# A change to a kernel

A Trainium2 kernel in raw Bass. Each change is traced through the code before it is run; then its result is given, and at the end why.

## The inputs

From the reference program:

~~~python
D_MODEL = 1024
BATCH = 1
SEQ = 256
DEPTH = 1
ATT_Q_HEADS = 8
ATT_KV_HEADS = 2
ATT_HEAD_DIM = 64
WINDOW = 128
ATT_BLOCK = 128
GLA_HEADS = 4
GLA_DK = 64
GLA_DV = 128
GLA_GATE_RANK = 16
GLA_GATE_NORMALIZER = 16.0
GLA_CHUNK = 64
N_EXPERTS = 32
TOP_K = 4
D_EXPERT = 1024
SWIGLU_LIMIT = 7.0
SWIGLU_ALPHA = 1.702
MOE_BLOCK = 128
NORM_EPS = 1e-6
ATT_WIDTH = ATT_Q_HEADS * ATT_HEAD_DIM
ATT_KV_WIDTH = ATT_KV_HEADS * ATT_HEAD_DIM
GLA_K_WIDTH = GLA_HEADS * GLA_DK
GLA_V_WIDTH = GLA_HEADS * GLA_DV
MIX_WIDTH = ATT_WIDTH + GLA_V_WIDTH
IN_SPLITS = (ATT_WIDTH, ATT_KV_WIDTH, ATT_KV_WIDTH, GLA_K_WIDTH, GLA_K_WIDTH, GLA_V_WIDTH, GLA_V_WIDTH, GLA_GATE_RANK)
IN_WIDTH = 2 * ATT_WIDTH + 2 * ATT_KV_WIDTH + 2 * GLA_K_WIDTH + 2 * GLA_V_WIDTH + GLA_GATE_RANK - ATT_WIDTH
HEAD_DIM = 64
NSA_HEADS = 4
NSA_W = NSA_HEADS * HEAD_DIM
NSA_CMP_LEN = 32
NSA_CMP_STRIDE = 16
NSA_CMP_HIDDEN = 256
NSA_SEL_BLOCK = 64
NSA_TOPN = 16
NSA_WINDOW = 512
MOBA_HEADS = 4
BIG = 1e9
def setup_inputs(seed=0):
    out = dict(first_inputs(seed))
    for name, value in second_inputs(seed + 1).items():
        if name != "x":
            out[name + "_2"] = value
    for name, value in third_inputs(seed + 2).items():
        if name != "x":
            out[name + "_3"] = value
    return out
def setup_inputs(seed=0):
    import zlib
    import numpy as np
    out = dict(_drawn_inputs(seed))
    spreads = {}
    factors = {'g_post_mix': 2.821,
     'g_post_ffn': 5.619,
     'sinks': 3.042,
     'b_mlp1': 4.62,
     'b_mlp2': 5.574,
     'c_3': 8.0,
     'w_ada_3': 8.0,
     'b_ada_3': 8.0,
     'norm1_3': 8.0,
     'norm2_3': 8.0,
     'w_in_3': 8.0,
     'w_ret_o_3': 8.0,
     'q_norm_3': 8.0,
     'kv_norm_3': 8.0,
     'w_uq_3': 8.0,
     'w_ukv_3': 8.0,
     'w_mla_o_3': 8.0,
     'w_out_3': 8.0,
     'w_grp_3': 8.0,
     'b_grp_3': 64.0,
     'w_exp_3': 8.0,
     'b_exp_3': 64.0,
     'w1_3': 8.0,
     'w3_3': 8.0,
     'w2_3': 8.0,
     'final_norm_3': 7.933}
    for name, (base, spread) in spreads.items():
        noise = np.random.default_rng([zlib.crc32(name.encode()), seed]).standard_normal(out[name].shape)
        drawn = base * np.exp(spread * noise) if base else spread * noise
        out[name] = __import__('jax').numpy.asarray(drawn.astype(out[name].dtype))
    for name, factor in factors.items():
        out[name] = (out[name] * factor).astype(out[name].dtype)
    return out
~~~

## The kernel

This version passes the check below. Parts that the changes do not touch are left out, as marked.

~~~python
from contextlib import ExitStack
import numpy as np
import concourse.bass as bass
from concourse import mybir
F32 = mybir.dt.float32
ALU = mybir.AluOpType
ACT = mybir.ActivationFunctionType
AX = mybir.AxisListType
P = 128
S = 256
NT = S // P
D = 1024
KT = D // P
E1, F1 = 32, 1024
TOP1 = 4
E3, F3, G3, PG3 = 32, 256, 4, 8
# ... lines 17 to 20 left out
SLOTS = 3
SLAB = 4096
BANK = 512
PBANKS = 3
NEG = -1.0e30
FLOOR = -1.0e20
C1 = 64
# ... lines 28 to 33 stand in the diff
BLK, PART = 16, 4
NBLK, NPART = S // BLK, BLK // PART
STAGES = [
    ("ada1a", [2] * 4, 0), ("rel", [], 1), ("h1T", [], 4), ("in1", [2, 3, 2, 2, 2], 0), ("gate1", [], 1), ("flip", [], 5),
    ("ada1b", [2] * 8, 0), ("mix1T", [], 4), ("out1", [2, 2], 0), ("h2T", [], 4), ("route1", [], 1), ("gates1T", [], 1), ("rank1", [], 1),
# ... lines 39 to 43 left out
    ("mlaT", [], 4), ("mlao", [2, 2], 0), ("mergeT", [], 4), ("out3", [2, 2], 0),
    ("u2T", [], 4), ("route3", [], 1), ("rank3", [], 1),
]
def product_plan():
    first, end, first_slab, release, product, slab = {}, {}, {}, [], 0, 0
    for name, per_slab, extra in STAGES:
        first[name], first_slab[name] = product, slab
# ... lines 51 to 55 left out
        end[name] = product
    return first, end, first_slab, release
def constants():
# ... lines 59 to 77 left out
    before = np.broadcast_to((e[None, :] < e[:, None]).reshape(1, -1), (P, 1024))
# ... lines 79 to 98 left out
def landed_plan():
    at, out = [0] * SLOTS, []
# ... lines 101 to 105 left out
def build(nc, I, out, rel_scratch, dbg=None):
    first, end, first_slab, release = product_plan()
    landed = landed_plan()
    with ExitStack() as ctx:
        def sb(name, shape):
            return ctx.enter_context(nc.sbuf_tensor(name, shape, F32))
        def sem(name):
            return ctx.enter_context(nc.semaphore(name))
        ring = sb("ring", [P, SLOTS, SLAB])
        X = sb("X", [P, NT, D])
        H = sb("H", [P, NT, D])
# ... lines 117 to 128 left out
        ident = sb("ident", [P, P])
# ... lines 130 to 135 left out
        work = ctx.enter_context(nc.sbuf_tensor("work", [P, ROUNDS3 + 1], mybir.dt.int32))
# ... lines 137 to 142 left out
        scr = sb("scr", [P, 13312])
        ps = ctx.enter_context(nc.psum_tensor("ps", [P, 8, BANK], F32))
        def shaped(v, shape):
            names = "abcd"[:len(shape)]
            if len(shape) == 1:
                return v
            return v.rearrange(f"p ({' '.join(names)}) -> p {' '.join(names)}",
                               **{k: s for k, s in zip(names, shape)})
        def carve(base, *shape):
            n = int(np.prod(shape))
            assert base + n <= 13312, (base, shape)
            return shaped(scr[:, base:base + n], shape)
# ... lines 155 to 158 left out
        iota = rows[:, 1792:1792 + C]
# ... lines 160 to 173 left out
        slab_landed = [sem(f"slab_landed{i}") for i in range(SLOTS)]
        product_ready, product_free = sem("product_ready"), sem("product_free")
        consts_landed, first_landed = sem("consts_landed"), sem("first_landed")
        vec_landed = [sem(f"vec_landed{i}") for i in range(GVSLOTS)]
        vec_used = sem("vec_used")
        zeros_ready = sem("zeros_ready")
        rel_stored, rel_landed = sem("rel_stored"), sem("rel_landed")
        moe1_params_landed = sem("moe1_params_landed")
        block2_params_landed, tables_landed, before_landed = sem("block2_params"), sem("tables"), sem("before_landed")
        x_landed, stored = sem("x_landed"), sem("stored")
        dve_step, act_step = sem("dve_step"), sem("act_step")
        var_ready, std_ready = sem("var_ready"), sem("std_ready")
        cond_ready, h1_ready, abs_ready, glog_ready, loglog_ready = (sem(n) for n in (
            "cond_ready", "h1_ready", "abs_ready", "glog_ready", "loglog_ready"))
        mix_ready, h2_ready, route_shift, route_exp, gates_ready = (sem(n) for n in (
            "mix_ready", "h2_ready", "route_shift", "route_exp", "gates_ready"))
        m1 = {n: sem("m1_" + n) for n in (
            "listed", "pick", "pick_back", "gather", "gather_read", "back", "back_read", "up_read", "glu", "sig", "hidden", "turn",
            "turn_read", "down", "down_read", "scatter", "sum", "sum_read", "step")}
# ... lines 193 to 201 stand in the diff
            "y2_ready", "relu_ready", "x2_ready", "u1_ready", "cq_ready", "rope_ready"))
        ret_scores, ret_decayed, ret_out, ret_copied, ret_ready, mlarope_ready = (sem(n) for n in (
            "ret_scores", "ret_decayed", "ret_out", "ret_copied", "ret_ready", "mlarope_ready"))
        ret_gated, merge_ready, u2_ready, final_ready, mla_ready, convsilu_ready = (sem(n) for n in (
            "ret_gated", "merge_ready", "u2_ready", "final_ready", "mla_ready", "convsilu_ready"))
        att = {n: sem("att_" + n) for n in (
            "scores", "scores_read", "shift", "probs", "turned", "turned_copied", "out", "out_read", "sink")}
        lin = {n: sem("lin_" + n) for n in (
# ... lines 210 to 213 left out
        ada_bias, ada_quarters = scr[0:6 * D // P, 6144:6144 + P], carve(6272, P)
# ... lines 215 to 234 left out
        cmp1, cmp2, before = carve(9664, 32, 32), carve(10688, 32, 32), carve(11776, 32, 32)
        SEL, PROD = carve(9216, PASSES, E1), carve(10752, PASSES, E1)
        m1_slabs = [shaped(ring[:, j, :], (KT, BANK)) for j in range(3)] + [
# ... lines 238 to 263 left out
        RV, RG = carve(4096, NT, D), carve(6144, NT, D)
        RTMP = carve(8192, 2, 4, S)
        RT = carve(8192, 4, 2, S)
        CQ, CKV, KPE = carve(10240, NT, 384), carve(11008, NT, S), carve(11520, 2, S)
        CQT, CKVT = carve(12032, 3, S), carve(12800, 2, S)
        MG1, MG2 = carve(0, NT, D), MOD[:, 0:2, :]
        QNT, QPE, KNT, VV = carve(0, 8, S), carve(2048, 2, 4, S), carve(4096, 8, S), carve(9472, NT, D)
# ... lines 271 to 283 stand in the diff
            units.append((kind, tile, group, nk, width))
        for t in range(NT):
            for grp in range(2):
                unit("window", t, grp, P * (t + 1), 64)
# ... lines 288 to 322 left out
        def kpn(ap):
            return ap.rearrange("(k p) n -> p k n", p=P)
        def slot(s, k, n, off=0):
            return shaped(ring[:, s % SLOTS, off:off + k * n], (k, n))
        n_first, n_consts = 4, 28
        @block.sync
        def _(sp):
            at = [0]
            def slab():
                s = at[0]
                at[0] += 1
                if s >= SLOTS:
                    sp.wait_ge(product_ready, release[s - SLOTS])
                return s
            def load(s, dst, src):
                sp.dma_start(dst, src).then_inc(slab_landed[s % SLOTS], 16)
# ... lines 339 to 342 left out
            with nc.allow_non_contiguous_dma("short vectors"):
                for dst, src in ((cvec[:, 0, :], I["c"][0].rearrange("(p k) -> p k", k=KT)),
                                 (cvec[:, 1, :], I["c_3"][0].rearrange("(p k) -> p k", k=KT)),
                                 (ada_bias, I["b_ada"][0].rearrange("(n c) -> n c", c=P)), (ident[:, :], I["c_ident"])):
                    sp.dma_start(dst, src).then_inc(first_landed, 16)
            sp.dma_start(X[:, :, :], I["x"][0].rearrange("(a p) n -> p a n", p=P)).then_inc(x_landed, 16)
# ... lines 349 to 355 left out
            def expert_slab(e, j):
                cols_ = slice(BANK * j, BANK * (j + 1))
                sp.dma_start(b1row[32 * j:32 * j + 1, :], I["b_mlp1"][0][e:e + 1, cols_] if isinstance(e, int)
                             else I["b_mlp1"][0][bass.ds(e, 1), cols_]).then_inc(m1_landed[j], 16)
                sp.dma_start(m1_slabs[j], kpn(I["w_mlp1"][0][e][:, cols_])).then_inc(m1_landed[j], 16)
            sp.wait_ge(product_ready, end["out1"])
            for j in range(3):
                expert_slab(0, j)
            sp.wait_ge(h2_ready, 1)
            expert_slab(0, 3)
            sp.wait_ge(m1["listed"], 1)
            with sp.Fori(1, E1) as e:
                through = sp.value_load(work[0:1, bass.ds(e + (THROUGH - 1), 1)], min_val=1, max_val=PASSES)
                for j in range(4):
                    sp.wait_ge(m1_up[j // 2], through)
                    expert_slab(e, j)
            n_passes = sp.value_load(work[0:1, 0:1], min_val=E1, max_val=PASSES)
            sp.wait_ge(m1_up[1], n_passes)
# ... lines 374 to 392 left out
            for grp in range(2):
                s = slab()
                load(s, slot(s, 3, 768), kpn(I["w_uq_3"][0][:, 768 * grp:768 * (grp + 1)]))
                pe_cols = kpn(I["w_uq_3"][0]).rearrange("p k (h c) -> p k h c", h=8)
                for half in range(2):
                    dst = shaped(ring[:, s % SLOTS, 2304:3072], (3, 4, 64))[:, :, :, 32 * half:32 * half + 32]
# ... lines 399 to 401 left out
            s = slab()
            load(s, slot(s, 2, 2048), kpn(I["w_ukv_3"][0]))
            column_slabs(I["w_mla_o_3"][0], [0, 512, 1024])
            column_slabs(I["w_out_3"][0], [0, 512, 1024])
# ... lines 406 to 424 stand in the diff
        @block.gpsimd
        def _(pool):
            n = [0]
            def const(dst, src):
# ... lines 429 to 477 left out
            pool.dma_start(BIASR, bass.AP(rs.tensor, 0, [[1, P], [BANK, 8], [1, S]])).then_inc(rel_landed, 16)
# ... lines 479 to 486 left out
            pool.dma_start(before, I["c_before"].rearrange("p (a b) -> p a b", a=32)).then_inc(moe1_params_landed, 16)
            vector(4)
            vector(5)
            def expert_slab(e, j):
                pool.dma_start(m1_slabs[j], kpn(I["w_mlp2"][0][e][:, BANK * (j - 4):BANK * (j - 3)])).then_inc(m1_landed[j], 16)
# ... lines 492 to 494 left out
            with pool.Fori(1, E1) as e:
                through = pool.value_load(work[0:1, bass.ds(e + (THROUGH - 1), 1)], min_val=1, max_val=PASSES)
                pool.wait_ge(m1["down"], through)
                for j in (4, 5):
                    expert_slab(e, j)
            pool.wait_ge(m1["sum"], 1)
            pool.dma_start(cw2, I["nsa_cmp_w2_2"][0].rearrange("a (c p) n -> p a c n", p=P)).then_inc(block2_params_landed, 16)
            pool.dma_start(pww, kpn(I["conv_pw_w_2"][0])).then_inc(block2_params_landed, 16)
# ... lines 503 to 514 left out
        def _(pe):
# ... lines 516 to 521 left out
            def close(mm):
                mm.then_inc(product_ready, 1)
                done[0] += 1
            def weights(s):
                pe.wait_ge(slab_landed[s % SLOTS], landed[s])
            def mm_k(o, lhs, rhs, nk, begin=True, end=True):
                for k in range(nk):
                    mm = pe.matmul(o, lhs(k), rhs(k), start=begin and k == 0, stop=end and k == nk - 1)
                return mm
            def turn(src, dst_k=None):
# ... lines 532 to 568 left out
            def modulation(name, j, i):
                at = i - (4 if name == "ada1b" else 0)
# ... lines 571 to 699 left out
            w2 = slot(s + 2, KT, BANK)
# ... lines 701 to 749 left out
            def sum_bank(a, half):
                return ps[:, 4 + 2 * a + half, :]
# ... lines 752 to 755 left out
            def gather(n):
                pe.wait_ge(m1["pick"], n + 1)
                if not (isinstance(n, int) and n == 0):
                    pe.wait_ge(m1["gather_read"], n)
                for k in range(KT):
                    mm = mm_k(ps[:, 3, C1 * k:C1 * (k + 1)], lambda a: H[:, a, P * k:P * (k + 1)], lambda a: PICK[:, a, :], NT)
                mm.then_inc(m1["gather"], 1)
            def back(n):
                pe.wait_ge(m1["pick_back"], n + 1)
                for a in range(NT):
                    mm = pe.transpose(ps[:, 2, S + P * a:S + P * (a + 1)], PICKG[:, a, :, :].rearrange("p t c -> p (t c)"),
                                      ident[:, :])
                mm.then_inc(m1["back"], 1)
            def up(n, b, e):
# ... lines 770 to 786 left out
            def down(n, e):
                pe.wait_ge(m1["turn_read"], 2 * n + 2)
                pe.wait_ge(m1["back_read"], n + 1)
                for j in (4, 5):
                    pe.wait_ge(m1_landed[j], 16 * e + 16)
                for k in range(KT):
                    b, s_, c = k // 4, k // 2 % 2, k % 2
                    for s in range(2):
                        mm = pe.matmul(ps[C1 * s:C1 * (s + 1), 2, :], aT[:, 2 * b + c, C1 * s_:C1 * (s_ + 1)],
                                       m1_slabs[4 + s][:, k, :], start=k == 0, stop=k == KT - 1)
                mm.then_inc(m1["down"], 1)
            def scatter(n, last=False):
                pe.wait_ge(m1["down_read"], n + 1)
                for a in range(NT):
                    for half in range(2):
                        mm = pe.matmul(sum_bank(a, half), GPT[C1 * half:C1 * (half + 1), P * a:P * (a + 1)],
                                       YS[C1 * half:C1 * (half + 1), :], start=False, stop=last, skip_group_check=True)
                mm.then_inc(m1["sum" if last else "scatter"], 1)
# ... lines 805 to 819 left out
            pe.sem_inc(m1["scatter"], 1)
# ... lines 821 to 846 left out
            w1 = slot(s + 1, KT, 396)
# ... lines 848 to 999 left out
            turn(H)
            pe.wait_ge(product_free, end["u2T"])
            tokens(lambda k: wr3[:, k, :], G3 + E3)
            pe.wait_ge(product_free, end["route3"])
            pe.wait_ge(m3["zero"], 1)
            for a in range(NT):
                for half in range(2):
                    pe.matmul(sum_bank(a, half), ones[0:1, 0:P], zero_row, start=True, stop=False, skip_group_check=True)
            b = bank()
            for a in range(NT):
                pe.matmul(b[:, G3 * a:G3 * (a + 1)], tri[:, :], MASK3[:, a, :], start=True, stop=a == 0)
                if a == 1:
                    pe.matmul(b[:, G3:2 * G3], ones[:, 0:P], MASK3[:, 0, :], start=False, stop=True)
# ... lines 1013 to 1065 stand in the diff
            mm.then_inc(m3["sum"], 1)
        @block.scalar
        def _(act):
            done = [0]
            steps = [0]
            roots = [0]
            def step(ins):
                ins.then_inc(act_step, 1)
                steps[0] += 1
                act.wait_ge(act_step, steps[0])
            def product():
                g = done[0]
                act.wait_ge(product_ready, g + 1)
# ... lines 1079 to 1082 left out
            def two(b, n=S):
                return b[:, 0:2 * n].rearrange("p (c n) -> p c n", c=2)
# ... lines 1085 to 1126 left out
            def linear_attention(n, cum, LQb, KDb, LDb, dst, dv):
# ... lines 1128 to 1144 left out
                for a in range(NT):
                    act.activation(dst[:, a, :], ps[:, 4 + a, 0:4 * dv], ACT.Copy).then_inc(lin["read"], 1)
# ... lines 1147 to 1151 left out
            act.activation(csil[:, :, :], cvec[:, :, :], ACT.Silu).then_inc(cond_ready, 1)
# ... lines 1153 to 1197 left out
            def gathered(n):
                if not (isinstance(n, int) and n == 0):
                    act.wait_ge(m1_up[1], n)
                act.wait_ge(m1["gather"], n + 1)
                act.activation(XG, ps[:, 3, :].rearrange("p (k c) -> p k c", k=KT), ACT.Copy).then_inc(m1["gather_read"], 1)
            def way_back(n):
                act.wait_ge(m1["back"], n + 1)
                act.activation(GPT, ps[:, 2, S:2 * S], ACT.Copy).then_inc(m1["back_read"], 1)
            def gate(n, b):
                act.wait_ge(m1["glu"], 2 * n + b + 1)
                act.activation(sig[:, b, :], glu[:, b, :], ACT.Sigmoid, scale=1.702).then_inc(m1["sig"], 1)
            def turned_hidden(n, b):
                act.wait_ge(m1["turn"], 2 * n + b + 1)
                act.activation(aT[:, 2 * b:2 * b + 2, :], two(ps[:, 2 - b, :], P), ACT.Copy).then_inc(m1["turn_read"], 1)
            def outputs(n):
                act.wait_ge(m1["scatter"], n + 1)
                act.wait_ge(m1["down"], n + 1)
                act.activation(YS, ps[:, 2, :], ACT.Copy).then_inc(m1["down_read"], 1)
# ... lines 1216 to 1232 left out
            act.wait_ge(m1["sum"], 1)
            for a in range(NT):
                act.activation(Y[:, a, :].rearrange("p (c n) -> p c n", c=2), ps[:, 4 + 2 * a:6 + 2 * a, :], ACT.Copy)\
                    .then_inc(m1["sum_read"], 1)
# ... lines 1237 to 1270 left out
            act.activation(CTOK[:, :, :], CTOK[:, :, :], ACT.Silu).then_inc(convsilu_ready, 1)
# ... lines 1272 to 1301 left out
            for h in range(4):
                act.wait_ge(ret_out, h + 1)
                act.activation(Y[:, :, S * h:S * (h + 1)], two(ps[:, 6 + h % 2, :]), ACT.Copy).then_inc(ret_copied, 1)
# ... lines 1305 to 1313 left out
            for grp in range(2):
                for j in range(2):
                    read(QNT[:, 4 * grp + 2 * j:4 * grp + 2 * j + 2, :], two(product()))
                for j in range(2):
                    read(QPE[:, j, 2 * grp:2 * grp + 2, :], two(product()))
            for j in range(4):
                read(KNT[:, 2 * j:2 * j + 2, :], two(product()))
# ... lines 1321 to 1325 left out
            wide(H)
            root(2)
            turned()
            read(LR[:, :, :], two(product(), G3 + E3))
            act.wait_ge(route_shift, 2)
# ... lines 1331 to 1355 stand in the diff
                    .then_inc(m3["sum_read"], 1)
            root(2)
        @block.vector
        def _(dve):
# ... lines 1360 to 1362 left out
            def step(ins):
                ins.then_inc(dve_step, 1)
                steps[0] += 1
                dve.wait_ge(dve_step, steps[0])
            def tell(ins, signal, value):
                ins.then_inc(signal, 1)
                dve.wait_ge(signal, value)
# ... lines 1370 to 1394 left out
            def rms_modulate(src, shift, scale, stage, ready, value, mod_stage=None):
# ... lines 1396 to 1399 left out
                for a in range(NT):
                    ins = dve.scalar_tensor_tensor(H[:, a, :], src[:, a, :], rstd[:, a:a + 1], g, ALU.mult, ALU.mult)
# ... lines 1402 to 1409 left out
            def add_gated_norm(src, gate):
# ... lines 1411 to 1414 left out
                for a in range(NT):
                    ins = dve.scalar_tensor_tensor(src[:, a, :], src[:, a, :], rstd[:, a:a + 1], g, ALU.mult, ALU.mult)
# ... lines 1417 to 1437 left out
            def shift(u):
# ... lines 1439 to 1443 left out
                for pair in range(2):
                    ins = dve.scalar_tensor_tensor(
# ... lines 1446 to 1456 left out
            def finish(u):
# ... lines 1458 to 1461 left out
                    step(dve.tensor_tensor(st["sum"], st["sum"], st["sink"], ALU.add))
                else:
                    step(dve.tensor_scalar(st["sum"], st["sum"], 1e-30, None, ALU.max))
# ... lines 1465 to 1470 left out
                at = {"window": 256 * grp, "moba": 256, "mla": 512 * grp}.get(kind, 0)
# ... lines 1472 to 1483 left out
            def linear_attention(n, q, k, cum, LQb, KDb, LDb, AT):
                c4 = cum.rearrange("p c (b i) -> p c b i", i=BLK)
                step(dve.tensor_copy(LQb[:, :, 0, :], c4[:, :, 0, :]))
                for pair in range(2):
                    ins = dve.tensor_tensor(LQb[:, pair, 1:, :], c4[:, pair, 1:, :],
# ... lines 1489 to 1515 left out
                for h in range(2):
                    for pair in range(2):
                        rows_ = slice(64 * h, 64 * h + 64)
# ... lines 1519 to 1521 left out
                for b in range(1, NPART):
                    ins = dve.tensor_tensor(before_part[b - 1], before_part[b - 1], k4[:, :, :, 0:PART * b], ALU.mult)
                    step(ins) if b < NPART - 1 else tell(ins, lin["sub"], n + 1)
                for pair in range(2):
                    step(dve.tensor_tensor(ld4[pair], ld4[pair], later(q, pair), ALU.mult))
                    ins = dve.tensor_tensor(LDb[:, pair], LDb[:, pair], earlier(k, pair), ALU.mult)
# ... lines 1528 to 1531 left out
                for h in range(2):
                    for pair in range(2):
                        rows_ = slice(64 * h, 64 * h + 64)
                        ins = dve.tensor_tensor(QD[rows_, pair, :, h, :], q4[rows_, pair, :, :], LQb[rows_, pair, :, :], ALU.mult)
# ... lines 1536 to 1562 left out
            def log_sigmoid_sums(n, z, part, cum, factor):
                dve.wait_ge(loglog_ready, n)
                for c in range(2):
                    ins = dve.scalar_tensor_tensor(part[:, c, :], z[:, c, :], 0.0, part[:, c, :], ALU.min, ALU.subtract)
# ... lines 1567 to 1578 left out
            def ranks(dst, v, groups, n, c1, c2, order):
                shape = [P, groups, n, n] if groups > 1 else [P, n, n]
                ax = 2 if groups > 1 else 1
                other, own = v.unsqueeze(ax).to_broadcast(shape), v.unsqueeze(ax + 1).to_broadcast(shape)
# ... lines 1583 to 1623 left out
            def pick(n, astep):
                astep(dve.tensor_copy(rcur, RANK[:, :, n]))
                astep(dve.tensor_scalar(PICK[:, 0, :], slots, rcur[:, 0:1], None, ALU.is_equal))
                tell(dve.tensor_scalar(PICK[:, 1, :], slots, rcur[:, 1:2], None, ALU.is_equal), m1["pick"], n + 1)
            def pick_back(n, astep):
                astep(dve.tensor_copy(rcur2, RANK[:, :, n]))
                astep(dve.tensor_copy(gcur, GATE[:, :, n]))
                for a in range(NT):
                    ins = dve.tensor_scalar(PICKG[:, a, :, :], slots.unsqueeze(1).to_broadcast([P, 2, C1]), rcur2[:, a:a + 1],
                                            gcur[:, a:a + 1], ALU.is_equal, ALU.mult)
                    if a == 0:
                        astep(ins)
                tell(ins, m1["pick_back"], n + 1)
# ... lines 1637 to 1670 left out
            def expert_pass(n):
                own = [0]
# ... lines 1673 to 1684 left out
                    tell(dve.tensor_scalar(lin1[:, b, :], ps[:, b, 1:BANK:2], 7.0, -7.0, ALU.min, ALU.max), m1["up_read"],
                         2 * n + b + 1)
# ... lines 1687 to 1700 left out
            for kv in range(2):
                for r in range(2):
                    for jh in range(2):
                        hs = slice(64 * r, 64 * r + 64)
                        ins = dve.tensor_tensor(
# ... lines 1706 to 1715 left out
            for i in range(1, CONVW):
                for c in range(2):
                    ins = dve.scalar_tensor_tensor(CACC[:, c, :], CA[:, c, i:i + S], convw[:, c, i:i + 1], CACC[:, c, :],
# ... lines 1719 to 1744 left out
            dve.sem_inc(y2_ready, 1)
# ... lines 1746 to 1754 left out
            for r in (RQ, RK):
# ... lines 1756 to 1762 left out
                ins = dve.tensor_tensor(x2, x2, RTMP[:, 0], ALU.add)
# ... lines 1764 to 1773 left out
            for a in range(NT):
                step(dve.scalar_tensor_tensor(CQ[:, a, :], CQ[:, a, :], rstd[:, 2 * a:2 * a + 1], qn_row, ALU.mult, ALU.mult))
                ins = dve.scalar_tensor_tensor(CKV[:, a, :], CKV[:, a, :], rstd[:, 2 * a + 1:2 * a + 2], kvn_row, ALU.mult, ALU.mult)
# ... lines 1777 to 1802 left out
            dve.sem_inc(mla_ready, 1)
# ... lines 1804 to 1806 left out
            dve.wait_ge(product_free, end["out3"])
# ... lines 1808 to 1810 left out
            dve.wait_ge(product_free, end["route3"])
# ... lines 1812 to 1836 left out
            def passes(rank, mask, counted, groups, column, ready):
# ... lines 1838 to 1840 left out
                for r in range(ROUNDS):
                    step(dve.tensor_scalar(rank[:, :, groups * r:groups * (r + 1)], r0, -1.0 - C * r, None, ALU.add))
                step(dve.tensor_reduce(moment[:, 0:1], counted[:, NT * groups:(NT + 1) * groups], AX.X, ALU.max))
                step(dve.tensor_scalar(moment[:, 1:2], moment[:, 0:1], float(C), 1.0, ALU.is_gt, ALU.add))
                for r in range(2, ROUNDS):
                    step(dve.tensor_scalar(moment[:, 2:3], moment[:, 0:1], float(C * r), None, ALU.is_gt))
                    step(dve.tensor_tensor(moment[:, 1:2], moment[:, 1:2], moment[:, 2:3], ALU.add))
                step(dve.tensor_copy(work[:, column:column + 1], moment[:, 1:2]))
# ... lines 1849 to 1888 stand in the diff
                moments(X[:, a, :], a)
            inverse_roots(NT, 1e-6, square=True)
            g = vector()
            for a in range(NT):
                ins = dve.scalar_tensor_tensor(H[:, a, :], X[:, a, :], rstd[:, a:a + 1], g, ALU.mult, ALU.mult)
# ... lines 1894 to 1896 left out
            dve.sem_inc(final_ready, 1)
OUT_SHAPE = (1, S, D)
# ... lines 1899 to 1912 left out
~~~

## The check

Each version is built for the chip and then run in the instruction-level simulator with its race detector on. The run must end, and the outputs must be finite and agree with the reference within bounds. A version can fail by a data race, a semaphore race, a deadlock, NaN or inf, wrong values, a read of memory that it has not written, or a refusal by the build. The simulator fills memory that was never written with NaN and refuses most reads of bytes that still belong to an earlier tile.

## Change 1, to the kernel above

~~~diff
--- before.py
+++ after.py
@@ -28,6 +28,10 @@
 PASSES = E1 + TOP1 * S // C1
 C = 96
 ROUNDS = -(-S // C)
+SUBS = C // 32
+JOBS = 4
+TURNS = PG3 * SUBS // JOBS
+GROUP_STEPS = 4
 EXPERT_STEPS = 7
 OF_PASS, THROUGH = 1, 1 + PASSES
 ROUNDS3 = THROUGH + E1
@@ -193,9 +197,9 @@
         m1_up = [sem(f"m1_up{b}") for b in range(2)]
         m1_landed = [sem(f"m1_landed{i}") for i in range(6)]
         m3 = {n: sem("m3_" + n) for n in (
-            "rounds", "pick", "gather", "gather_read", "up", "up_read", "sil", "hidden", "down", "down_read",
-            "scatter", "sum", "sum_read", "zero", "step", "pair_step")}
-        m3_landed = [sem(f"m3_landed{i}") for i in range(SLOTS)]
+            "rounds", "pick", "pick_back", "gather", "gather_read", "gates", "up", "sil", "hidden", "turn", "turn_read",
+            "used", "down_read", "back", "back_read", "scatter", "sum", "sum_read", "zero", "step")}
+        m3_landed = [sem(f"m3_landed{i}") for i in range(6)]
         x1_ready, blocks_ready, conv_ready, convln_ready, keep_ready, log_ready = (sem(n) for n in (
             "x1_ready", "blocks_ready", "conv_ready", "convln_ready", "keep_ready", "log_ready"))
         y2_ready, relu_ready, x2_ready, u1_ready, cq_ready, rope_ready = (sem(n) for n in (
@@ -271,13 +275,17 @@
         YM = carve(0, NT, D)
         LR, GE, LE = carve(0, NT, 36), carve(128, NT, E3), carve(256, NT, G3 + E3)
         cmp3, cmp4 = carve(512, 4, 8, 8), carve(768, 4, 8, 8)
-        XG3, aT3 = carve(5120, KT, C), carve(5888, 2, 2, C)
-        sil3 = carve(6272, 2, 2, C)
-        YA = scr[0:C, 6656:7680]
-        PICK3, RANK3, MASK3 = carve(7680, NT, C), carve(7872, NT, 16), carve(7904, NT, G3)
-        PT3, GS, gcur3, rcur3 = scr[0:C, 7936:8192], scr[0:C, 8192:8224], scr[0:C, 8224:8226], carve(8226, NT)
-        MASKED3 = carve(8232, 3 * G3)
-        zero_row = scr[0:1, 8256:8768]
+        PICKB, RANK3 = carve(1024, NT, C), carve(1216, NT, 16)
+        MASK3, MASKED3 = carve(1248, NT, G3), carve(1256, 3 * G3)
+        rcur3, rcurb = carve(1268, NT), carve(1270, NT)
+        PT3, GSUB, GJOB = scr[0:C, 1280:1536], carve(1536, SUBS, PG3), carve(1560, TURNS)
+        GE3 = carve(1600, NT, (ROUNDS * G3 + 1) * PG3)
+        zero_row = scr[0:1, 1824:2336]
+        XG3, hT3 = carve(5120, KT, C), carve(5888, 2, 4 * C)
+        sil3, aS3 = carve(6656, 2, F3), carve(7168, 2, F3)
+        YS3, PICK3 = scr[0:C, 7680:8704], carve(8704, NT, 2 * C)
+        m3_slabs = [shaped(v.rearrange("p k n -> p (k n)"), (2, KT, F3)) for v in m1_slabs[0:4]] + [
+            shaped(v.rearrange("p k n -> p (k n)"), (4, D)) for v in m1_slabs[4:]]
         before3 = carve(4096, 32, 32)
         units = []
         def unit(kind, tile, group, nk, width):
@@ -406,19 +414,20 @@
             w1 = I["w1_3"][0].rearrange("g e d f -> (g e) d f")
             w3e = I["w3_3"][0].rearrange("g e d f -> (g e) d f")
             w2 = I["w2_3"][0].rearrange("g e f d -> (g e) f d")
-            sp.wait_ge(product_ready, end["out3"])
+            sp.wait_ge(product_ready, end["route3"])
             sp.wait_ge(m3["rounds"], 1)
             n_rounds = sp.value_load(work[0:1, ROUNDS3:ROUNDS3 + 1], min_val=1, max_val=ROUNDS)
             with sp.Fori(0, n_rounds) as r:
-                with sp.Fori(0, E3 // 2) as h:
-                    n = E3 // 2 * r + h
-                    for j in range(2):
-                        sp.wait_ge(m3["up"], 2 * n + j + 1)
-                        sp.dma_start(slot(j, KT, F3), kpn(w1[2 * h + j])).then_inc(m3_landed[j], 16)
-                        sp.dma_start(slot(j, KT, F3, 2048), kpn(w3e[2 * h + j])).then_inc(m3_landed[j], 16)
-                    sp.wait_ge(m3["down"], 4 * n + 1)
-                    sp.dma_start(shaped(ring[:, 2, :], (4, D)),
-                                 w2[bass.ds(2 * h, 2)].rearrange("e (k p) n -> p (e k) n", p=P)).then_inc(m3_landed[2], 16)
+                with sp.Fori(0, E3 // 4) as q:
+                    n = E3 // 4 * r + q
+                    for j in range(4):
+                        sp.wait_ge(m3["up"], SUBS * n + min(j, 2) + 1)
+                        sp.dma_start(m3_slabs[j][:, 0], kpn(w1[4 * q + j])).then_inc(m3_landed[j], 16)
+                        sp.dma_start(m3_slabs[j][:, 1], kpn(w3e[4 * q + j])).then_inc(m3_landed[j], 16)
+                    for j in (4, 5):
+                        sp.wait_ge(m3["used"], 2 * n + j - 3)
+                        sp.dma_start(m3_slabs[j], w2[bass.ds(4 * q + 2 * (j - 4), 2)].rearrange("e (k p) n -> p (e k) n", p=P))\
+                            .then_inc(m3_landed[j], 16)
             sp.wait_ge(final_ready, 1)
             sp.dma_start(out[0].rearrange("(a p) n -> p a n", p=P), H[:, :, :]).then_inc(stored, 16)
             sp.wait_ge(stored, 16)
@@ -1013,53 +1022,99 @@
             for a in range(NT):
                 mm = pe.matmul(b[:, 2 * G3:3 * G3], ones[:, 0:P], MASK3[:, a, :], start=a == 0, stop=a == 1)
             close(mm)
-            pe.sem_inc(m3["up"], 2)
-            pe.sem_inc(m3["down"], 1)
-            pe.sem_inc(m3["scatter"], 1)
+            pe.sem_inc(m3["up"], SUBS)
+            pe.sem_inc(m3["used"], 2)
+            def gather(n):
+                pe.wait_ge(m3["pick"], n + 1)
+                if not (isinstance(n, int) and n == 0):
+                    pe.wait_ge(m3["turn_read"], TURNS * n)
+                for half in range(2):
+                    for k in range(4):
+                        mm = mm_k(ps[:, half, C * k:C * (k + 1)], lambda a: H[:, a, P * (4 * half + k):P * (4 * half + k + 1)],
+                                  lambda a: PICK3[:, a, 0:C], NT)
+                    if half == 0:
+                        for s in range(SUBS):
+                            mm = mm_k(ps[:, 0, 4 * C + PG3 * s:4 * C + PG3 * (s + 1)], lambda a: PICK3[:, a, 32 * s:32 * s + P],
+                                      lambda a: GE3[:, a, bass.ds(PG3 * n, PG3)], NT)
+                    mm.then_inc(m3["gather"], 1)
+            def back(n):
+                pe.wait_ge(m3["pick_back"], n + 1)
+                pe.wait_ge(m3["down_read"], n + 1)
+                for a in range(NT):
+                    mm = pe.transpose(ps[0:C, 2, P * a:P * (a + 1)], PICKB[:, a, :], ident[:, :])
+                mm.then_inc(m3["back"], 1)
+            def scatter(n):
+                pe.wait_ge(m3["back_read"], n + 1)
+                for a in range(NT):
+                    for half in range(2):
+                        mm = pe.matmul(sum_bank(a, half), PT3[:, P * a:P * (a + 1)], YS3[:, BANK * half:BANK * (half + 1)],
+                                       start=False, stop=False, skip_group_check=True)
+                mm.then_inc(m3["scatter"], 1)
+            def jobs(n, i):
+                m = 2 * n + i // SUBS
+                mine = [(JOBS * (i % SUBS) + t) // SUBS for t in range(JOBS)]
+                for j in sorted(set(mine)):
+                    pe.wait_ge(m3_landed[j], 32 * m + 32)
+                if i >= 2:
+                    pe.wait_ge(m3["turn_read"], TURNS * n + i - 1)
+                for k in range(KT):
+                    for t in range(JOBS):
+                        s = (i + t) % SUBS
+                        mm = pe.matmul(ps[32 * t:32 * (t + 1), i % 2, :].rearrange("p (x f) -> p x f", x=2),
+                                       XG3[:, k, 32 * s:32 * (s + 1)], m3_slabs[mine[t]][:, :, k, :], start=k == 0, stop=k == KT - 1)
+                mm.then_inc(m3["up"], 1)
+            def turn_jobs(n, i):
+                pe.wait_ge(m3["hidden"], TURNS * n + i + 1)
+                for c in range(2):
+                    mm = pe.transpose(ps[:, i % 2, P * c:P * (c + 1)], aS3[:, i % 2, P * c:P * (c + 1)], ident[:, :])
+                mm.then_inc(m3["turn"], 1)
+            def down(n, x):
+                m, j = 2 * n + x // 4, 4 + x % 4 // 2
+                pe.wait_ge(m3["turn_read"], TURNS * n + (SUBS * x + SUBS - 1) // JOBS + 1)
+                pe.wait_ge(m3_landed[j], 16 * m + 16)
+                for half in range(2):
+                    for c in range(2):
+                        mm = pe.matmul(ps[0:C, 2 + half, :], hT3[:, c, C * (x % 4):C * (x % 4 + 1)],
+                                       m3_slabs[j][:, 2 * (x % 2) + c, BANK * half:BANK * (half + 1)],
+                                       start=x == 0 and c == 0, stop=x == PG3 - 1 and c == 1)
+                if x % 2:
+                    mm.then_inc(m3["used"], 1)
+            def group_pass(n, first=False):
+                pe.wait_ge(m3["gather_read"], 2 * n + 2)
+                jobs(n, 0)
+                jobs(n, 1)
+                if not first:
+                    back(n - 1)
+                turn_jobs(n, 0)
+                jobs(n, 2)
+                turn_jobs(n, 1)
+                if not first:
+                    scatter(n - 1)
+                down(n, 0)
+                jobs(n, 3)
+                turn_jobs(n, 2)
+                down(n, 1)
+                jobs(n, 4)
+                turn_jobs(n, 3)
+                down(n, 2)
+                down(n, 3)
+                jobs(n, 5)
+                turn_jobs(n, 4)
+                down(n, 4)
+                turn_jobs(n, 5)
+                down(n, 5)
+                gather(n + 1)
+                down(n, 6)
+                down(n, 7)
             pe.wait_ge(m3["rounds"], 1)
-            n_rounds = pe.value_load(work[0:1, ROUNDS3:ROUNDS3 + 1], min_val=1, max_val=ROUNDS)
+            n_groups = G3 * pe.value_load(work[0:1, ROUNDS3:ROUNDS3 + 1], min_val=1, max_val=ROUNDS)
             pe.wait_ge(product_free, end["rank3"])
-            with pe.Fori(0, n_rounds) as r:
-                with pe.Fori(0, G3) as g:
-                    n = G3 * r + g
-                    pe.wait_ge(m3["pick"], n + 1)
-                    pe.wait_ge(m3["down_read"], 16 * n + 2)
-                    pe.wait_ge(m3["up_read"], 8 * n + 2)
-                    for half in range(2):
-                        for k in range(4):
-                            mm = mm_k(ps[:, 2 + half, C * k:C * (k + 1)],
-                                      lambda a: H[:, a, P * (4 * half + k):P * (4 * half + k + 1)],
-                                      lambda a: PICK3[:, a, :], NT)
-                        mm.then_inc(m3["gather"], 1)
-                    for a in range(NT):
-                        pe.transpose(ps[0:C, 0, P * a:P * (a + 1)], PICK3[:, a, :], ident[:, :])
-                    mm_k(ps[0:C, 0, S:S + E3], lambda a: PICK3[:, a, :], lambda a: GE[:, a, :], NT).then_inc(m3["gather"], 1)
-                    with pe.Fori(0, PG3 // 2) as h:
-                        m = PG3 // 2 * n + h
-                        pe.wait_ge(m3["gather_read"], 3 * n + 3)
-                        for j in range(2):
-                            pe.wait_ge(m3_landed[j], 32 * m + 32)
-                            pe.wait_ge(m3["up_read"], 2 * m + j + 1)
-                            for x in range(2):
-                                w = slot(j, KT, F3, 2048 * x)
-                                for c in range(2):
-                                    mm = mm_k(ps[:, j, C * (2 * x + c):C * (2 * x + c + 1)],
-                                              lambda k: w[:, k, P * c:P * (c + 1)], lambda k: XG3[:, k, :], KT)
-                            mm.then_inc(m3["up"], 1)
-                        pe.wait_ge(m3_landed[2], 16 * m + 16)
-                        w = shaped(ring[:, 2, :], (4, D))
-                        for j in range(2):
-                            pe.wait_ge(m3["hidden"], 2 * m + j + 1)
-                            for half in range(2):
-                                pe.wait_ge(m3["down_read"], 4 * m + 2 * j + half + 1)
-                                mm_k(ps[0:C, 2 + half, :], lambda k: aT3[:, j, k, :],
-                                     lambda k: w[:, 2 * j + k, BANK * half:BANK * (half + 1)], 2).then_inc(m3["down"], 1)
-                    pe.wait_ge(m3["down_read"], 16 * n + 18)
-                    for a in range(NT):
-                        for half in range(2):
-                            mm = pe.matmul(sum_bank(a, half), PT3[:, P * a:P * (a + 1)], YA[:, BANK * half:BANK * (half + 1)],
-                                           start=False, stop=False, skip_group_check=True)
-                    mm.then_inc(m3["scatter"], 1)
+            gather(0)
+            group_pass(0, first=True)
+            with pe.Fori(1, n_groups) as n:
+                group_pass(n)
+            back(n_groups - 1)
+            scatter(n_groups - 1)
             for a in range(NT):
                 for half in range(2):
                     mm = pe.matmul(sum_bank(a, half), ones[0:1, 0:P], zero_row, start=False, stop=True, skip_group_check=True)
@@ -1331,25 +1386,44 @@
             act.activation(LE[:, :, :], LE[:, :, :], ACT.Exp).then_inc(route_exp, 1)
             read(MASKED3[:, :], product()[:, 0:3 * G3])
             act.wait_ge(m3["rounds"], 1)
-            n_rounds = act.value_load(work[0:1, ROUNDS3:ROUNDS3 + 1], min_val=1, max_val=ROUNDS)
-            with act.Fori(0, n_rounds) as r:
-                with act.Fori(0, G3) as g:
-                    n = G3 * r + g
-                    for half in range(2):
-                        act.wait_ge(m3["gather"], 3 * n + half + 1)
-                        act.activation(XG3[:, 4 * half:4 * half + 4, :],
-                                       ps[:, 2 + half, 0:4 * C].rearrange("p (k c) -> p k c", k=4), ACT.Copy)\
-                            .then_inc(m3["gather_read"], 1)
-                    act.wait_ge(m3["gather"], 3 * n + 3)
-                    act.activation(PT3, ps[0:C, 0, 0:S], ACT.Copy)
-                    act.activation(GS, ps[0:C, 0, S:S + E3], ACT.Copy).then_inc(m3["gather_read"], 1)
-                    with act.Fori(0, PG3 // 2) as h:
-                        m = PG3 // 2 * n + h
-                        for j in range(2):
-                            act.wait_ge(m3["up"], 2 * m + j + 3)
-                            act.wait_ge(m3["up_read"], 2 * m + j + 1)
-                            act.activation(sil3[:, j, :, :], ps[:, j, 0:2 * C].rearrange("p (c s) -> p c s", c=2), ACT.Silu)\
-                                .then_inc(m3["sil"], 1)
+            n_groups = G3 * act.value_load(work[0:1, ROUNDS3:ROUNDS3 + 1], min_val=1, max_val=ROUNDS)
+            def gathered(n):
+                for half in range(2):
+                    act.wait_ge(m3["gather"], 2 * n + half + 1)
+                    if half == 0:
+                        act.activation(GSUB, ps[:, 0, 4 * C:4 * C + SUBS * PG3].rearrange("p (s e) -> p s e", s=SUBS), ACT.Copy)
+                    act.activation(XG3[:, 4 * half:4 * half + 4, :], ps[:, half, 0:4 * C].rearrange("p (k c) -> p k c", k=4),
+                                   ACT.Copy).then_inc(m3["gather_read"], 1)
+            def gate(n, i):
+                act.wait_ge(m3["up"], TURNS * n + i + 1 + SUBS)
+                act.activation(sil3[:, i % 2, :], ps[:, i % 2, 0:F3], ACT.Silu).then_inc(m3["sil"], 1)
+            def turned_jobs(n, i):
+                act.wait_ge(m3["turn"], TURNS * n + i + 1)
+                at = P * (i % SUBS)
+                act.activation(hT3[:, :, at:at + P], two(ps[:, i % 2, :], P), ACT.Copy).then_inc(m3["turn_read"], 1)
+            def way_back(n):
+                act.wait_ge(m3["back"], n + 1)
+                act.activation(PT3, ps[0:C, 2, 0:S], ACT.Copy).then_inc(m3["back_read"], 1)
+            def group_pass(n, first=False):
+                gate(n, 0)
+                gate(n, 1)
+                if not first:
+                    way_back(n - 1)
+                turned_jobs(n, 0)
+                gate(n, 2)
+                turned_jobs(n, 1)
+                for i in range(3, TURNS):
+                    gate(n, i)
+                    turned_jobs(n, i - 1)
+                turned_jobs(n, TURNS - 1)
+                gathered(n + 1)
+                act.wait_ge(m3["used"], PG3 // 2 * (n + 1) + 2)
+                act.activation(YS3.rearrange("p (c n) -> p c n", c=2), ps[0:C, 2:4, :], ACT.Copy).then_inc(m3["down_read"], 1)
+            gathered(0)
+            group_pass(0, first=True)
+            with act.Fori(1, n_groups) as n:
+                group_pass(n)
+            way_back(n_groups - 1)
             act.wait_ge(m3["sum"], 1)
             for a in range(NT):
                 act.activation(Y[:, a, :].rearrange("p (c n) -> p c n", c=2), ps[:, 4 + 2 * a:6 + 2 * a, :], ACT.Copy)\
@@ -1849,40 +1923,48 @@
                 dve.sem_inc(ready, 1)
                 return dve.value_load(work[0:1, column:column + 1], min_val=1, max_val=ROUNDS)
             step(dve.memset(zero_row, 0.0))
+            step(dve.memset(GE3, 0.0))
+            for r in range(ROUNDS):
+                step(dve.tensor_copy(GE3[:, :, E3 * r:E3 * (r + 1)], GE[:, :, :]))
             tell(dve.tensor_copy(MASK3[:, :, :], GSEL.rearrange("p (a g) -> p a g", a=NT)), m3["zero"], 1)
             dve.wait_ge(product_free, end["rank3"])
             n_rounds = passes(RANK3[:, :, :], MASK3[:, :, :], MASKED3, G3, ROUNDS3, m3["rounds"])
-            dve.sem_inc(m3["up_read"], 2)
-            dve.sem_inc(m3["down_read"], 2)
-            with dve.Fori(0, n_rounds) as r:
-                with dve.Fori(0, G3) as g:
-                    n = G3 * r + g
-                    dve.tensor_copy(rcur3, RANK3[:, :, n]).then_inc(m3["step"], 1)
-                    dve.wait_ge(m3["step"], 3 * n + 1)
-                    dve.tensor_scalar(PICK3[:, 0, :], iota, rcur3[:, 0:1], None, ALU.is_equal).then_inc(m3["step"], 1)
-                    dve.wait_ge(m3["step"], 3 * n + 2)
-                    tell(dve.tensor_scalar(PICK3[:, 1, :], iota, rcur3[:, 1:2], None, ALU.is_equal), m3["pick"], n + 1)
-                    dve.wait_ge(m3["scatter"], n + 1)
-                    dve.memset(YA, 0.0).then_inc(m3["step"], 1)
-                    with dve.Fori(0, PG3 // 2) as h:
-                        m = PG3 // 2 * n + h
-                        dve.wait_ge(m3["gather_read"], 3 * n + 3)
-                        dve.wait_ge(m3["step"], 3 * n + 3)
-                        dve.tensor_copy(gcur3, GS[:, bass.ds(PG3 * g + 2 * h, 2)]).then_inc(m3["pair_step"], 1)
-                        dve.wait_ge(m3["pair_step"], m + 1)
-                        for j in range(2):
-                            dve.wait_ge(m3["sil"], 2 * m + j + 1)
-                            tell(dve.tensor_tensor(aT3[:, j, :, :], sil3[:, j, :, :],
-                                                   ps[:, j, 2 * C:4 * C].rearrange("p (c s) -> p c s", c=2), ALU.mult),
-                                 m3["hidden"], 2 * m + j + 1)
-                            dve.sem_inc(m3["up_read"], 1)
-                        for j in range(2):
-                            for half in range(2):
-                                i = 4 * m + 2 * j + half
-                                y = YA[:, BANK * half:BANK * (half + 1)]
-                                dve.wait_ge(m3["down"], i + 2)
-                                tell(dve.scalar_tensor_tensor(y, ps[0:C, 2 + half, :], gcur3[:, j:j + 1], y, ALU.mult, ALU.add),
-                                     m3["down_read"], i + 3)
+            n_groups = G3 * n_rounds
+            def group_step(n, i, ins):
+                ins.then_inc(m3["step"], 1)
+                dve.wait_ge(m3["step"], GROUP_STEPS * n + i)
+            def pick(n, before, own):
+                group_step(before, own, dve.tensor_copy(rcur3, RANK3[:, :, n]))
+                for a in range(NT):
+                    ins = dve.tensor_scalar(PICK3[:, a, :].rearrange("p (x c) -> p x c", x=2),
+                                            iota.unsqueeze(1).to_broadcast([P, 2, C]), rcur3[:, a:a + 1], None, ALU.is_equal)
+                    group_step(before, own + 1, ins) if a == 0 else tell(ins, m3["pick"], n + 1)
+            def pick_back(n, before, own):
+                group_step(before, own, dve.tensor_copy(rcurb, RANK3[:, :, n]))
+                for a in range(NT):
+                    ins = dve.tensor_scalar(PICKB[:, a, :], iota, rcurb[:, a:a + 1], None, ALU.is_equal)
+                    group_step(before, own + 1, ins) if a == 0 else tell(ins, m3["pick_back"], n + 1)
+            def group_pass(n, first=False):
+                dve.wait_ge(m3["gather_read"], 2 * n + 1)
+                for t in range(JOBS):
+                    for s in range(SUBS):
+                        rows_, e = slice(32 * t, 32 * (t + 1)), (JOBS * s + t) // SUBS
+                        ins = dve.tensor_copy(GJOB[rows_, s:TURNS:SUBS], GSUB[rows_, s, e:PG3:4])
+                tell(ins, m3["gates"], n + 1)
+                dve.wait_ge(m3["gather"], 2 * n + 2)
+                pick(n + 1, n, 3)
+                for i in range(TURNS):
+                    dve.wait_ge(m3["sil"], TURNS * n + i + 1)
+                    tell(dve.scalar_tensor_tensor(aS3[:, i % 2, :], ps[:, i % 2, F3:2 * F3], GJOB[:, i:i + 1], sil3[:, i % 2, :],
+                                                  ALU.mult, ALU.mult), m3["hidden"], TURNS * n + i + 1)
+                    if i == 1:
+                        if not first:
+                            dve.wait_ge(m3["back"], n)
+                        pick_back(n, n, 5)
+            pick(0, 0, 1)
+            group_pass(0, first=True)
+            with dve.Fori(1, n_groups) as n:
+                group_pass(n)
             dve.wait_ge(m3["sum_read"], NT)
             add_gated(Y, 5)
             for a in range(NT):
~~~

### Trace

1. Hunks in order.
   - Constants: `SUBS`=3, `JOBS`=4, `TURNS`=6, `GROUP_STEPS`=4; C=96 and ROUNDS=3 are unchanged.
   - Semaphores: the `m3` names are replaced and `m3_landed` goes from 3 to 6.
   - Carves: `PICKB` to `zero_row` at 1024–2336, `XG3` to `PICK3` at 5120–9088, and `m3_slabs` over `m1_slabs`.
   - SP: loads per quad of experts, gated by `up` and `used`, with `route3` replacing `out3`.
   - PE: gather in banks 0/1, jobs and turns in banks 0/1, down in banks 2/3, back in bank 2, scatter in banks 4–7.
   - ACT: the copies and Silu, with `YS3` and `PT3`.
   - DVE: `GE3`, `GJOB`, picks, and the gated product `aS3`.

2. Carves. MASKED3 is 1256–1268, rcur3 1268–1270, rcurb 1270–1272, PT3 1280–1536, GSUB 1536–1560, GJOB 1560–1566. GE3 has 2·104=208 words, 1600–1808; zero_row is 1824–2336. XG3 is 5120–5888, hT3 5888–6656, sil3 to 7168, aS3 to 7680, YS3 to 8704, PICK3 (384) to 9088. Against LR, GE, LE, cmp3 and cmp4 (up to 1024) and before3 (4096–5120) nothing overlaps. Where `m1_slabs[3:6]` and GSEL lie is left out, so nothing rests on that.

3. SP against PE, slabs 0–3. `mine` gives experts 0,0,0,1 for i%3=0, then 1,1,2,2, then 2,3,3,3. Slab 0 is last read by job 0, slab 1 by job 1, slabs 2 and 3 by job 2. With `sem_inc(m3["up"], SUBS)`, job i' of quad n-1 brings `up` to 3n+i'+1, and SP waits `SUBS * n + min(j, 2) + 1`: 3n+1, 3n+2, 3n+3, 3n+3. Quad 0 needs 3, which is preloaded. For group 1's first quad (n=2), j=0 waits 7, which is job 3 of group 0. These match.

4. Slabs 4–5. `used` starts at 2. For quad n, slab 4 waits 2n+1 and slab 5 waits 2n+2, exactly the odd `down` calls of quad n-1. PE waits 32m+32 for two DMAs on one semaphore. Could a later quad's increments fill that count? No: the next pair is issued only after `up` shows a job that had itself waited for the full 32.

5. Can the loads deadlock? SP issues quad 1's slabs 0–3 needing only `up`≥6, that is jobs 0–2 of group 0, and only then waits `used`≥3 (down 1). On PE, jobs 3 precedes down 1 but needs only slabs 0 and 1. Down 4 needs slab 4 of quad 1, released by down 1. No cycle.

6. PE/ACT/DVE order in a pass. PE: jobs 0,1, back, turn 0, jobs 2 (turn_read 6n+1), turn 1, scatter, down 0, jobs 3 (6n+2), turn 2, down 1, jobs 4 (6n+3), turn 3, down 2,3, jobs 5 (6n+4), turn 4, down 4, turn 5, down 5, gather(n+1) (6n+6), down 6,7. ACT: gates 0,1, way_back, turned 0, gate 2, turned 1, gate 3, turned 2, gate 4, turned 3, gate 5, turned 4,5, gathered, then the copy of banks 2/3. Each ACT wait names a PE instruction whose own turn_read ACT has already issued. DVE's pick(n+1) waits only `gather`≥2n+2, and pick_back waits `back`≥n, whose PE side needs pick_back≥n and down_read≥n from the group before. It moves forward.

7. Step counter. pick(0,0,1) makes 2 increments. In group n, pick waits 4n+3 and 4n+4, and pick_back waits 4n+5 and 4n+6. For n=1 the count before is 6 and the first wait is 7. Correct.

8. Gate layout. The gates matmul takes `PICK3[:, a, 32 * s:32 * s + P]`, at most 64+128=192, the width of 2C. Row p then holds slot (32s+p)%96. Job i, strip t uses sub-block (i+t)%3. With u=4(i%3)+t, the expert is u//3 and the sub-block u%3, which equals (i+t)%3. `GJOB[rows_, s:TURNS:SUBS]` takes columns s and s+3 from experts e and e+4, two elements on each side even for s=2, e=3. The step-slice rounding is that of `1:BANK:2` filling 256 columns.

9. hT3 layout. Job i writes columns 128(i%3)…, so strip u lands at 32u and expert x%4 at 96(x%4), as `down` reads. The down waits are x=0→1, 1→2, 2→3, 3→3, 4→4, 5→5, 6→6, 7→6, each the last job holding the expert. Overwrite by turned 3 (columns 0–127, experts 0 and 1): turn 3 is issued after down 1. Turned 4 and 5 come after down 3. The Trainium skill's tensor-engine page says matmuls start and complete in program order, so PE signals cover earlier reads.

10. PSUM. Gather in bank 0 fills 384+24=408 columns, each two-matmul sum closed before the next start. Jobs hold four open sums in one bank, one per 32-partition quadrant. Does a later strip's start wipe another's partial? The skill's PSUM page says first_mm clears the bank only on the quadrants written, so no. Output is 2·256=512 columns, one bank. Turn writes bank i%2 only after `hidden`, which follows both the ACT and DVE reads. Bank 2: back waits down_read, and down(n,0) follows scatter(n-1), which waits back_read, so way_back's read has ended. The removed `up_read` waits are replaced by turn_read, which comes later in the same chain.

11. Buffer reuse. XG3 and GSUB are rewritten after gather(n+1), which follows jobs 5; DVE's GSUB reads precede `hidden`. YS3 is rewritten after `used` 4(n+1)+2, past scatter(n-1). PT3 is rewritten after back(n), past scatter(n-1). sil3 and aS3 halves return after turn_read of i-2. PICKB is rewritten after back(n-1).

12. Look-ahead past the end. With three rounds the last pass calls pick(12) and gather(12). GE3 has 13·8=104 columns, memset before the copies, so 96–103 are zero. RANK3 has 16 columns, but the printed loop fills only 0–11. Is column 12 unwritten? The loop derives every round from `r0`, whose definition is left out; a width of 4·(3+1) would suit holding r0 in 12–15. Printed lines do not decide it, and with fewer rounds the column is not reached. The gathered result is never used by a job.

13. Values. DVE forms up·gate·silu before down, which equals gating after down by linearity. The instruction has one PSUM input. x=0 is w1 and goes to Silu; x=1 is w3. Empty slots gather zeros, so their outputs are zero. scatter(n_groups-1) runs before the closing zero matmul, and H is rewritten only after `sum`.

14. Weighing. No printed line fails. The riskiest new access is the write of group outputs into bank 2 beside the transposed pick, closed by `pe.wait_ge(m3["back_read"], n + 1)` before down. What stays open is RANK3 column 12 and the unseen places of slabs 3–5; the `route3` wait fits their reuse. The forecast is a pass.

Verdict before the run: it passes the check (chance of passing: 79 in 100).

### Result

The version passed the check.

## Why change 1 passed

A near version deadlocked:

~~~text
DeadlockException: Deadlock detected!
simulate(): machine quiescent with 23 timeline(s) still parked — deadlock:
  core 0 I-4944: parked on SemWait { wait: SyncWait { sync_type: semaphore, id: 169, ant_name: Some("m3_hidden"), wait_mode: sem_ge_imm, wait_value: Some(1), wait_reg: None }, receive_overhead_ns: 29 }
  core 0 I-6446: parked on SemWait { wait: SyncWait { sync_type: semaphore, id: 170, ant_name: Some("m3_turn"), wait_mode: sem_ge_imm, wait_value: Some(1), wait_reg: None }, receive_overhead_ns: 8 }
[cut]
~~~

From that version to this one (the hunks that bear on the fault; 3 others are left out):

~~~diff
--- before.py
+++ after.py
@@ -1935,15 +1934,15 @@
                 ins.then_inc(m3["step"], 1)
                 dve.wait_ge(m3["step"], GROUP_STEPS * n + i)
-            def pick(n, done_before):
-                group_step(done_before, 1, dve.tensor_copy(rcur3, RANK3[:, :, n]))
+            def pick(n, before, own):
+                group_step(before, own, dve.tensor_copy(rcur3, RANK3[:, :, n]))
                 for a in range(NT):
                     ins = dve.tensor_scalar(PICK3[:, a, :].rearrange("p (x c) -> p x c", x=2),
                                             iota.unsqueeze(1).to_broadcast([P, 2, C]), rcur3[:, a:a + 1], None, ALU.is_equal)
-                    group_step(done_before, 2, ins) if a == 0 else tell(ins, m3["pick"], n + 1)
-            def pick_back(n, done_before):
-                group_step(done_before, 3, dve.tensor_copy(rcurb, RANK3[:, :, n]))
+                    group_step(before, own + 1, ins) if a == 0 else tell(ins, m3["pick"], n + 1)
+            def pick_back(n, before, own):
+                group_step(before, own, dve.tensor_copy(rcurb, RANK3[:, :, n]))
                 for a in range(NT):
                     ins = dve.tensor_scalar(PICKB[:, a, :], iota, rcurb[:, a:a + 1], None, ALU.is_equal)
-                    group_step(done_before, 4, ins) if a == 0 else tell(ins, m3["pick_back"], n + 1)
+                    group_step(before, own + 1, ins) if a == 0 else tell(ins, m3["pick_back"], n + 1)
             def group_pass(n, first=False):
                 dve.wait_ge(m3["gather_read"], 2 * n + 1)
@@ -1954,5 +1953,5 @@
                 tell(ins, m3["gates"], n + 1)
                 dve.wait_ge(m3["gather"], 2 * n + 2)
-                pick(n + 1, n + 1)
+                pick(n + 1, n, 3)
                 for i in range(TURNS):
                     dve.wait_ge(m3["sil"], TURNS * n + i + 1)
@@ -1962,6 +1961,6 @@
                         if not first:
                             dve.wait_ge(m3["back"], n)
-                        pick_back(n, n)
-            pick(0, 0)
+                        pick_back(n, n, 5)
+            pick(0, 0, 1)
             group_pass(0, first=True)
             with dve.Fori(1, n_groups) as n:
~~~

The near version broke at the DVE's own `m3["step"]` count. Each wait in `group_step` must name a total that its own instruction can reach, because the DVE waits there before issuing anything further.

`pick(0, 0, 1)` makes 2 increments, and `pick(n + 1, n, 3)` and `pick_back(n, n, 5)` make 2 each. Group n therefore starts at 4n+2 and waits for 4n+3, 4n+4, 4n+5 and 4n+6, each reached by the instruction just issued.

The near version called `pick(n + 1, n + 1)` with a fixed offset of 1. In group 0 its first copy brings the count to 3, but the wait asks for 4·1+1 = 5. The DVE parks before its first gated product, so `m3["hidden"]` stays 0.

That fits the printed message: one instruction is parked on `m3_hidden` at value 1, which matches PE's `turn_jobs(0, 0)`, and one on `m3_turn` at value 1, which matches ACT's `turned_jobs(0, 0)`. The DVE's own parked wait is not among the printed lines, but the count follows from the code. The deciding rule comes from the code: a wait whose value exceeds every increment issued before it on its only incrementing engine never ends.

On a chip. No chip run of this version is shown, and a pass in the simulator leaves that open.

The trace in hindsight. The forecast was right. Step 7 decided it: 2 increments before group 0, 6 before group 1, whose first wait is 7. Step 6 is false where it says pick(n+1) "waits only `gather`≥2n+2". Ahead of it stand `dve.wait_ge(m3["gather_read"], 2 * n + 1)` and the `gates` wait, and `pick` also waits on `step` at 4n+3 and 4n+4. The progress conclusion survives. Step 12 rested on the left-out definition of `r0`, and step 2 left the place of slabs 3–5 open. The pass shows no fault there in the simulated run. It does not settle column 12 of RANK3 unless that run took three rounds, which is not shown.

To carry over. When a look-ahead call is moved ahead of another user of one cumulative semaphore, list the increments in issue order through the prologue and two loop trips, and compare each wait with the count its own instruction leaves.
